# A change to a kernel

A Trainium2 kernel in Tile. Each change is traced through the code before it is run; then its result is given, and at the end why.

## The inputs

From the reference program:

~~~python
D_MODEL = 1024
BATCH = 1
SEQ = 256
DEPTH = 2
EPS = 1e-6
ROPE_THETA = 500000.0
POOL_GROUPS = 4
POOL_WINDOWS = (2, 4, 8, 16)
POOL_GROUP_DIM = D_MODEL // 8
POOL_WIDTH = POOL_GROUPS * POOL_GROUP_DIM
NSA_HEADS = D_MODEL // 128
NSA_KV_GROUPS = 2
NSA_HEAD_DIM = 64
NSA_ROT_DIM = NSA_HEAD_DIM // 4
NSA_WIDTH = NSA_HEADS * NSA_HEAD_DIM
NSA_KV_WIDTH = NSA_KV_GROUPS * NSA_HEAD_DIM
CMP_BLOCK = 32
CMP_STRIDE = 16
SEL_BLOCK = 64
SEL_TOPK = 16
WINDOW = 512
Q_BLOCK = 128
GLA_HEADS = 4
GLA_DK = D_MODEL // 16
GLA_DV = D_MODEL // 8
GLA_GATE_RANK = 16
GLA_TAU = 16.0
GLA_CHUNK = 64
GLA_WIDTH = GLA_HEADS * GLA_DV
N_BRANCHES = 3
BRANCH_WIDTH = D_MODEL // 2
D_FF = 4 * D_MODEL
PLE_DIM = 256
IN_SIZES = (POOL_WIDTH, NSA_WIDTH, 6 * NSA_KV_WIDTH, 3 * NSA_HEADS, GLA_HEADS * GLA_DK, GLA_HEADS * GLA_DK, GLA_WIDTH, GLA_GATE_RANK, GLA_WIDTH, N_BRANCHES * D_MODEL)
IN_WIDTH = sum(IN_SIZES)
kernel_name = "hybrid_pool_nsa_gla_gated_merge"
~~~

The reference program's inputs, by name, type and shape:

~~~text
x: float32 [1, 256, 1024]
p: float32 [2, 1, 256, 256]
positions: int32 [1, 256]
norm_mix: float32 [2, 1024]
w_in: float32 [2, 1024, 6440]
pool_w: float32 [2, 4, 128, 128]
pool_scale: float32 [2, 512]
cmp_pos_k: float32 [2, 32, 64]
cmp_w_k: float32 [2, 2048, 64]
cmp_pos_v: float32 [2, 32, 64]
cmp_w_v: float32 [2, 2048, 64]
gla_w_gate: float32 [2, 16, 256]
gla_b_gate: float32 [2, 256]
gla_norm: float32 [2, 128]
w_branch: float32 [2, 3, 512, 1024]
w_out: float32 [2, 1024, 1024]
norm_ffn: float32 [2, 1024]
w_ff1: float32 [2, 1024, 4096]
w_ff2: float32 [2, 4096, 1024]
norm_ple: float32 [2, 1024]
w_ple_gate: float32 [2, 1024, 1024]
w_ple_proj: float32 [2, 256, 1024]
norm_final: float32 [1024]
~~~

## The kernel

This version passes the check below. Parts that the changes do not touch are left out, as marked.

~~~python
import numpy as np
import concourse.bass as bass
import concourse.tile as tile
from concourse import mybir
F32 = mybir.dt.float32
F32R = mybir.dt.float32r
I32 = mybir.dt.int32
U32 = mybir.dt.uint32
AF = mybir.ActivationFunctionType
ALU = mybir.AluOpType
AX = mybir.AxisListType
PSUM = bass.MemoryType.PSUM
D = 1024
DEPTH = 2
EPS = 1e-6
NEG = -3.0e38
TAU_INV = 1.0 / 16.0
MAGIC = float(0x5F3759DF + 0x40000000 - 0x400000)
TWO_PI = 6.283185307179586
POOL_WINDOWS = (2, 4, 8, 16)
C_U, C_Q, C_KV, C_QK, C_V, C_AR, C_GM = 0, 512, 1024, 1816, 2328, 2840, 3368
K_ID, K_CAUS, K_GLA, K_CMP, K_SEL, K_INV, K_N = 0, 128, 256, 384, 416, 418, 426
RAW_BUFS = 3
HL_BUFS = 8
W_BUFS = 47
PREP_AHEAD = 5
LOAD_AHEAD = 4
LAST = 256
SEQ = "baqkvGuHIghi"
def _two_pi_parts():
    parts, rest = [], TWO_PI
    for lsb in (6, 15, 24):
        q = np.floor(rest * 2.0 ** lsb) / 2.0 ** lsb
        parts.append(float(q))
        rest -= q
    parts.append(float(np.float32(rest)))
    return parts
# ... lines 38 to 62 left out
    def __init__(self, src, slots=4, cols=512):
        self.src, self.slots, self.cols = src, slots, cols
        self.raw = None
        self.half = {}
class Group:
    quiet = False
    def __init__(self, unit, pairs, acc, first, last, post=None, cols=None):
        self.unit, self.pairs, self.acc, self.cols = unit, pairs, acc, cols or slice(0, unit.cols)
        self.first, self.last, self.post = first, last, post
class Columns:
    def __init__(self, unit, c, rhs, acc, first, last, post=None):
        self.unit, self.c, self.rhs, self.acc, self.first, self.last, self.post = unit, c, rhs, acc, first, last, post
class Hook:
    def __init__(self, fn):
        self.fn = fn
class Box:
    pass
def trunk(tc, x, p, positions, norm_mix, w_in, pool_w, pool_scale, cmp_pos_k, cmp_w_k, cmp_pos_v,
          cmp_w_v, gla_w_gate, gla_b_gate, gla_norm, w_branch, w_out, norm_ffn, w_ff1, w_ff2,
          norm_ple, w_ple_gate, w_ple_proj, norm_final, cst, pmat, out):
    nc = tc.nc
    mm = nc.tensor.matmul
    act = nc.scalar.activation
    tt = nc.vector.tensor_tensor
    ts = nc.vector.tensor_scalar
    stt = nc.vector.scalar_tensor_tensor
    from contextlib import ExitStack
    es = ExitStack()
    with es:
        cp = es.enter_context(tc.tile_pool(name="cp", bufs=1))
        wp = es.enter_context(tc.tile_pool(name="wp", bufs=W_BUFS))
        rp = es.enter_context(tc.tile_pool(name="rp", bufs=RAW_BUFS))
        hp = es.enter_context(tc.tile_pool(name="hp", bufs=HL_BUFS))
        gp = es.enter_context(tc.tile_pool(name="gp", bufs=1))
        sp = es.enter_context(tc.tile_pool(name="sp", bufs=2))
        pp = es.enter_context(tc.tile_pool(name="pp", bufs=8, space=PSUM))
        es.enter_context(tc.manual_schedule())
        serial = [0]
        def nm(s):
            serial[0] += 1
            return f"{s}{serial[0]}"
        def wt(dt=F32):
            return wp.tile([128, 512], dt, tag="w", name=nm("w"))
        def ps():
            return pp.tile([128, 512], F32, tag="ps", name=nm("ps"))
        def small(n, tag, bufs=2, dt=F32):
            return sp.tile([128, n], dt, tag=tag, name=nm(tag), bufs=bufs)
        load = nc.sync.dma_start
        h = [cp.tile([128, D], F32, name=f"h{t}") for t in range(2)]
        con = cp.tile([128, K_N], F32, name="con")
# ... lines 113 to 115 left out
        rst = cp.tile([128, 512], F32, name="rst")
        cols = cp.tile([128, 108], F32, name="cols")
        mixg = cp.tile([128, 16], F32, name="mixg")
        rope = cp.tile([128, 2, 2, 8], F32, name="rope")
        kbd = cp.tile([128, 32], F32, name="kbd")
        kbs = cp.tile([128, 64], F32R, name="kbs")
        final_gain = gp.tile([128, D], F32, name="final_gain")
        def gain(key, k):
            kind, i = key
            c = 8 * i + k
            return mixg[:, c:c + 1] if kind == "mix" else cols[:, {"ffn": 76, "ple": 92}[kind] + c:][:, 0:1]
        def prefetch(u):
            u.raw = rp.tile([128, u.slots, u.cols], F32, tag="raw", name=nm("raw"))
            if isinstance(u.src, list):
                for part, src in u.src:
                    load(u.raw[part], src)
            else:
                load(u.raw, u.src)
        def high(u, i):
            a, b = 2 * i, min(2 * i + 2, u.slots)
            hi = hp.tile([128, b - a, u.cols], F32R, tag="hi", name=nm("hi"))
            lo = hp.tile([128, b - a, u.cols], F32R, tag="lo", name=nm("lo"))
            act(hi, u.raw[:, a:b, :], AF.Copy)
            u.half[i] = (hi, lo)
        def low(u, i):
            a, b = 2 * i, min(2 * i + 2, u.slots)
            hi, lo = u.half[i]
            tt(lo, u.raw[:, a:b, :], hi.bitcast(F32), op=ALU.subtract)
        def newton(y, nh, tmp, engine=None, wide=False):
# ... lines 145 to 158 left out
        def square_half(s, t, c):
            junk = wt()
            act(junk, h[t][:, c * 512:(c + 1) * 512], AF.Square, scale=1.0 / 32, accum_out=s[:, c:c + 1])
            if c == 0:
                ts(s[:, 2:3], s[:, 0:1], EPS, None, op0=ALU.add)
        def rstd(s):
            ts(s[:, 3:4], s[:, 1:2], s[:, 2:3], -0.5, op0=ALU.add, op1=ALU.mult)
            newton(s[:, 4:5], s[:, 3:4], s[:, 5:6])
        def split_t(src, scale=1.0):
            q = ps()
            for k in range(4):
                nc.tensor.transpose(q[:, k * 128:(k + 1) * 128], src[:, k * 128:(k + 1) * 128], ident)
            return split(q, scale)
        def split(q, scale=1.0):
            hi, lo = wt(F32R), wt(F32R)
            act(hi, q, AF.Copy, scale=scale)
            if scale == 1.0:
                tt(lo, q, hi.bitcast(F32), op=ALU.subtract)
            else:
                stt(lo, q, scale, hi.bitcast(F32), op0=ALU.mult, op1=ALU.subtract)
            return hi, lo
        aT = {}
        rms, half_rms = {}, {}
        def turned(t, c):
            q = ps()
            for k in range(4):
                nc.tensor.transpose(q[:, k * 128:(k + 1) * 128], h[t][:, c * 512 + k * 128:c * 512 + (k + 1) * 128], ident)
            return q
        def gained(q, key, c, out):
            for part in range(2):
                for k in range(4):
                    src, g = q[:, k * 128:(k + 1) * 128], gain(key, 4 * c + k)
                    if part == 0:
                        act(out(0, k), src, AF.Copy, scale=g)
                    else:
                        stt(out(1, k), src, g, out(0, k).bitcast(F32), op0=ALU.mult, op1=ALU.subtract)
        def norm_t(t, key, cs=(0, 1), early=()):
            for c in cs:
                parts = wt(F32R), wt(F32R)
                aT.setdefault((key, t), []).append(parts)
                gained(early[0] if early else turned(t, c), key, c, lambda part, k: parts[part][:, k * 128:(k + 1) * 128])
        def norm_x(t, key, X):
            for c in range(2):
                gained(turned(t, c), key, c,
                       lambda part, k: X[4 * c + k][:, (2 * part + t) * 128:(2 * part + t + 1) * 128])
        def norm_s(t, key):
            s = small(8, "st", 6)
            for c in range(2):
                square_half(s, t, c)
            rstd(s)
            if key[0] == "ffn":
                tt(s[:, 6:7], s[:, 4:5], s[:, 4:5], op=ALU.mult)
            else:
                ts(s[:, 6:7], s[:, 4:5], 0.5, None, op0=ALU.mult)
            rms[key, t] = s[:, 4:5]
            half_rms[key, t] = s[:, 6:7]
        def lhs_of(parts, k):
            hi, lo = parts[k // 4]
            s = slice((k % 4) * 128, (k % 4) * 128 + 128)
            return hi[:, s], lo[:, s]
        sides = []
        def start(name, gen):
            sides.append([name, gen, 0])
        def pump():
            for s in sides:
                s[2] -= 1
            for s in list(sides):
                if s[2] <= 0:
                    sides.remove(s)
                    try:
                        s[2] = next(s[1]) or 1
                        sides.append(s)
                    except StopIteration:
                        pass
                    return
        def finish(name):
            for s in list(sides):
                if s[0] == name:
                    for _ in s[1]:
                        pass
                    sides.remove(s)
        items = []
        units = []
        def unit(src, slots=4, cols_=512):
            return Unit(src, slots, cols_)
        def col_unit(w, r0, c0, n):
            return unit(w[r0:r0 + 512, c0:c0 + n].rearrange("(k p) n -> p k n", p=128), 4, n)
        def rows_of(key):
            return lambda t, k: lhs_of(aT[key, t], k)
        def chunk(key, us, post, n=512, ts_=(0, 1), kts=8):
            res = []
            for t in ts_:
                box = Box()
                gs = []
                for j, u in enumerate(us):
                    pairs = [(s, (lambda t=t, k=4 * j + s: lhs_of(aT[key, t], k))) for s in range(4)]
                    gs.append(Group(u, pairs, (box, n), j == 0, j == len(us) - 1,
                                    (lambda t=t, b=box: post(t, b.ps)) if j == len(us) - 1 else None))
                res.append(gs)
            return res
        def rope_setup():
            pf = small(2, "posf", 1)
            nc.vector.tensor_copy(pf, pi_)
            inv = con[:, K_INV:K_INV + 8]
            b = [small(16, f"rp{i}", 1) for i in range(5)]
# ... lines 264 to 269 left out
            def nearest(dst, src):
                ts(dst, src, 1.0 / TWO_PI, big, op0=ALU.mult, op1=ALU.add)
                ts(dst, dst, big, None, op0=ALU.subtract)
            def less(k, part):
                stt(r, k, -part, r, op0=ALU.mult, op1=ALU.add)
# ... lines 275 to 296 left out
        def rotate(xv, t):
            tmp = wt().rearrange("p (a n c j) -> p a n c j", a=4, n=8, c=2)
            xr = xv[:, :, 0:16].rearrange("p n (c j) -> p n c j", c=2)
            for a in range(2):
                tt(tmp[:, a], xr, rope[:, t, a][:, None, None, :].to_broadcast([128, 8, 2, 8]), op=ALU.mult)
            tt(xr[:, :, 0], tmp[:, 0, :, 0], tmp[:, 1, :, 1], op=ALU.subtract)
            tt(xr[:, :, 1], tmp[:, 0, :, 1], tmp[:, 1, :, 0], op=ALU.add)
        def pool_gen(L, i):
# ... lines 305 to 311 left out
            for gpair in range(2):
                q = ps()
                for gg in range(2):
                    g = 2 * gpair + gg
                    c = slice(g * 128, (g + 1) * 128)
                    o = gg * 256
                    mm(q[:, o:o + 128], L.u[0][:, c], pmt[0][:, c], start=True, stop=True)
                    mm(q[:, o + 128:o + 256], L.u[0][:, c], pmt[1][:, c], start=True, stop=False)
                    mm(q[:, o + 128:o + 256], L.u[1][:, c], pmt[2][:, c], start=False, stop=True)
                s = wt()
                act(s, q, AF.Copy)
# ... lines 323 to 325 left out
            for t in range(2):
                q = ps()
                for g in range(4):
                    o = (g % 2) * 256 + t * 128
                    mm(q[:, g * 128:(g + 1) * 128], pw[:, g * 128:(g + 1) * 128], pooled[g // 2][:, o:o + 128],
                       start=True, stop=True)
                s = wt()
                sc = cols[:, i * 4:(i + 1) * 4][:, :, None].to_broadcast([128, 4, 128])
# ... lines 334 to 336 left out
        def att_gen(L, i):
# ... lines 338 to 343 left out
            for t in range(2):
                nc.gpsimd.memset(pbd[t], 0.0)
            kz = [(wt(F32R), wt(F32R)) for _ in range(2)]
            for g in range(2):
                for part in kz[g]:
                    nc.gpsimd.memset(part[(1 - g) * 64:(2 - g) * 64].bitcast(F32), 0.0)
            yield 2
            xs = [wt() for _ in range(2)]
            xv = [xt.rearrange("p (l v g n) -> p l v g n", l=8, v=2, g=2) for xt in xs]
            for a in range(2):
                nc.gpsimd.memset(xv[a][:, :, :, :, 15:16], 0.0)
            for kv in range(2):
                src = (L.k, L.v)[kv]
# ... lines 357 to 363 left out
                for r in range(2):
                    P = slice(64 * r, 64 * r + 64)
# ... lines 366 to 382 left out
            for g in range(2):
                G = slice(g * 64, g * 64 + 64)
# ... lines 385 to 387 left out
            q = ps()
            for l in range(16):
                mm(q[:, 0:64], wkv[l // 4][:, l % 4, :], xs[l // 8][:, (l % 8) * 64:(l % 8 + 1) * 64],
                   start=(l == 0), stop=(l == 15))
            nc.vector.tensor_copy(kbd[0:64, 0:16], q[0:64, 0:16])
            kk = small(16, "kk", 1)
            nc.vector.tensor_copy(kk[0:64], q[0:64, 16:32])
            vT = small(128, "vT", 1)
            nc.vector.tensor_copy(vT[64:128].rearrange("p (i e) -> p i e", i=4),
                                  q[64:128, 32:64][:, None, :].to_broadcast([64, 4, 32]))
            yield 1
            q = ps()
            nc.tensor.transpose(q[:, 0:64], vT[64:128, :], ident[64:128, 64:128])
            q2 = ps()
            mm(q2[64:128, 0:16], ident[0:64, 0:64], kk[0:64], start=True, stop=True)
            nc.vector.tensor_copy(kbd[64:128, 16:32], q2[64:128, 0:16])
            for part in range(2):
                dst = kbs[:, part * 32:(part + 1) * 32]
                if part == 0:
                    nc.vector.tensor_copy(dst, kbd)
                else:
                    tt(dst, kbd, kbs[:, 0:32].bitcast(F32), op=ALU.subtract)
            vbd = small(128, "vbd", 1)
            tt(vbd.rearrange("p (n d) -> p n d", n=2), q[:, 0:64][:, None, :].to_broadcast([128, 2, 64]),
               con[:, K_SEL:K_SEL + 2][:, :, None].to_broadcast([128, 2, 64]), op=ALU.mult)
            yield 2
            sums = [small(16, "sums", 2) for _ in range(2)]
            def weigh(ev, sm, th):
                ts(sm, sm, 1e-30, None, op0=ALU.max)
                nc.vector.reciprocal(sm, sm)
                stt(sm, th, 1.0, sm, op0=ALU.add, op1=ALU.mult)
                tt(ev, ev, sm[..., None].to_broadcast(list(ev.shape)), op=ALU.mult)
            ce = []
            for t in range(2):
                q = ps()
                for a in range(4):
                    A, o = slice(a * 128, (a + 1) * 128), q[:, a * 32:(a + 1) * 32]
                    mm(o, qT[t][0][:, A], kbs[:, 0:32], start=True, stop=False)
                    mm(o, qT[t][0][:, A], kbs[:, 32:64], start=False, stop=False)
                    mm(o, qT[t][1][:, A], kbs[:, 0:32], start=False, stop=True)
                e = small(128, "ce", 2)
                ev = e.rearrange("p (n c) -> p n c", n=8)
                tt(ev, q[:, 0:128].rearrange("p (n c) -> p n c", n=8),
                   con[:, K_CMP + 16 * t:K_CMP + 16 * (t + 1)][:, None, :].to_broadcast([128, 8, 16]), op=ALU.add)
                mx = small(8, "cmx", 2)
                nc.vector.tensor_reduce(mx, ev, axis=AX.X, op=ALU.max)
                ts(mx, mx, 0.5 * NEG, None, op0=ALU.max)
                tt(ev, ev, mx[:, :, None].to_broadcast([128, 8, 16]), op=ALU.subtract)
                act(e, e, AF.Exp)
                sm = small(8, "csm", 2)
                nc.vector.tensor_reduce(sm, ev, axis=AX.X, op=ALU.add)
                weigh(e.rearrange("p (i g c) -> p i g c", i=4, g=2), sm.rearrange("p (i g) -> p i g", i=4),
                      L.gate[t].rearrange("p (g i j) -> p i g j", g=2, j=3)[:, :, :, 0])
                ce.append(e)
                yield 5
            yield 1
            q = ps()
            for t in range(2):
                nc.tensor.transpose(q[:, t * 128:(t + 1) * 128], ce[t], ident)
            oT = []
            for t in range(2):
                for a in range(4):
                    nc.vector.tensor_copy(pbd[t][32 * a:32 * a + 32, a * 128:(a + 1) * 128],
                                          q[32 * a:32 * a + 32, t * 128:(t + 1) * 128])
                yield 1
            work = [(0, g, (2 * a, 2 * a + 1)) for a in range(2) for g in range(2)]
            work += [(1, g, (a,)) for a in range(4) for g in range(2)]
            st = [None] * len(work)
            def scores(n):
                t, g, hs = work[n]
                nk = 128 * (t + 1)
                q = ps()
                for a, hd in enumerate(hs):
                    o = q[:, a * 256:(a + 1) * 256].rearrange("p (b k) -> p b k", b=2) if t == 0 else q
                    A = slice(hd * 128, (hd + 1) * 128)
                    kh, kl = (k.rearrange("p (b k) -> p b k", b=2)[:, :, 0:128] if t == 0 else k for k in kz[g])
                    mm(o, qT[t][0][:, A], kh, start=True, stop=False)
                    mm(o, qT[t][0][:, A], kl, start=False, stop=False)
                    mm(o, qT[t][1][:, A], kh, start=False, stop=True)
                na = 512 // nk
                qv = q.rearrange("p (a k) -> p a k", a=na)
                dv = qv[:, :, nk - 128:nk]
                tt(dv, dv, causal[:, None, :].to_broadcast([128, na, 128]), op=ALU.add)
                mx = small(4, "mx", 4)
                nc.vector.tensor_reduce(mx[:, 0:na], qv, axis=AX.X, op=ALU.max, negate=True)
                e = wt()
                c = (g * 4 + hs[0]) * 2
                for a in range(na):
                    act(e[:, a * nk:(a + 1) * nk], q[:, a * nk:(a + 1) * nk], AF.Exp, bias=mx[:, a:a + 1],
                        accum_out=sums[t][:, c + a:c + a + 1])
                th = L.gate[t].rearrange("p (n j) -> p n j", j=3)[:, g * 4 + hs[0]:g * 4 + hs[-1] + 1, 1:3]
                weigh(e.rearrange("p (n b k) -> p n b k", n=len(hs), b=2),
                      sums[t][:, c:c + na].rearrange("p (n b) -> p n b", b=2), th)
                st[n] = e
            def turn(n):
                e = st[n]
                q = ps()
                for a in range(4):
                    nc.tensor.transpose(q[:, a * 128:(a + 1) * 128], e[:, a * 128:(a + 1) * 128], ident)
                s = wt()
                if n % 2:
                    act(s, q, AF.Copy)
                else:
                    nc.vector.tensor_copy(s, q)
                st[n] = s
            L.yB = []
            def mix(n):
                t, _, hs = work[n]
                if n in (0, 4):
                    oT.append(ps())
                    mm(oT[t], vbd, pbd[t], start=True, stop=False)
                o = oT[t][:, hs[0] * 128:(hs[-1] + 1) * 128]
                end = n + 2 == len(work) or work[n + 2][0] != t
                for br in range(2):
                    for b in range(t + 1):
                        for g in range(2):
                            G = slice(g * 64, (g + 1) * 64)
                            s = st[n + g].rearrange("p (n b k) -> p n b k", b=2, k=128)
                            rhs = s[:, :, br] if t == 0 else s[:, br, b]
                            mm(o[G].rearrange("p (n k) -> p n k", k=128) if t == 0 else o[G],
                               L.v[b][:, 256 + br * 128 + g * 64:256 + br * 128 + (g + 1) * 64], rhs,
                               start=False, stop=end and br == 1 and b == t)
                st[n] = st[n + 1] = None
                if end:
                    L.yB.append([split(oT[t], 0.5)])
            la, lb = 2, 4
            for n in range(len(work) + lb + 1):
                if n > lb and (n - lb) % 2:
                    mix(n - lb - 1)
                if la <= n < len(work) + la:
                    turn(n - la)
                if n < len(work):
                    scores(n)
                yield 3
        def gla_gen(L, i):
            wg, al = small(256, "wg", 1), small(256, "al", 1)
            nc.gpsimd.memset(wg, 0.0)
            nc.gpsimd.memset(al, 0.0)
            load(wg[0:16], gla_w_gate[i])
            gn = small(128, "gn", 1)
            load(gn, gla_norm[i].partition_broadcast(128))
            AT = []
            for t in range(2):
                a = wt()
                nc.gpsimd.memset(a, 0.0)
                AT.append(a)
            q = ps()
            for t in range(2):
                nc.tensor.transpose(q[0:16, t * 128:(t + 1) * 128], L.a[t], ident)
            nc.vector.tensor_copy(al[0:16], q[0:16, 0:256])
            yield 2
            q = ps()
            for b in range(2):
                mm(q[:, b * 256:(b + 1) * 256], wg[:, b * 128:(b + 1) * 128], al, start=True, stop=True)
            z = wt()
            for b in range(2):
                ts(z[:, b * 256:(b + 1) * 256], q[:, b * 256:(b + 1) * 256], cols[:, 8 + 2 * i + b:9 + 2 * i + b], None,
                   op0=ALU.add)
            e = wt()
            act(e, z, AF.Abs)
            act(e, e, AF.Exp, scale=-1.0)
            act(e, e, AF.Ln, bias=1.0)
            stt(z, z, 0.0, e, op0=ALU.min, op1=ALU.subtract)
            cs = wt()
            nc.vector.tensor_tensor_scan(cs, rst, z, 0.0, op0=ALU.mult, op1=ALU.add)
            yield 6
            csv = cs.rearrange("p (c n) -> p c n", n=64)
            dd = wt()
            tt(dd.rearrange("p (c n) -> p c n", n=64), csv[:, :, 63:64].to_broadcast([128, 8, 64]), csv, op=ALU.subtract)
            e1, e2 = wt(), wt()
            act(e1, cs, AF.Exp, scale=TAU_INV)
            act(e2, cs, AF.Exp, scale=-TAU_INV)
            act(dd, dd, AF.Exp, scale=TAU_INV)
            bl = small(8, "bl", 1)
            act(bl, csv[:, :, 63], AF.Exp, scale=TAU_INV)
            yield 6
            qs, kt = wt(), wt()
            k_s = [wt() for _ in range(2)]
            for par in range(2):
                nc.gpsimd.memset(k_s[par][(1 - par) * 64:(2 - par) * 64], 0.0)
            for half in range(2):
                q = ps()
                for b in range(2):
                    for t in range(2):
                        c = half * 256 + b * 128
                        nc.tensor.transpose(q[:, b * 256 + t * 128:b * 256 + (t + 1) * 128], L.qk[t][:, c:c + 128], ident)
                if half == 0:
                    stt(qs, q, 0.125, e1, op0=ALU.mult, op1=ALU.mult)
                else:
                    for par in range(2):
                        B = slice(par * 64, par * 64 + 64)
                        tt(k_s[par][B], q[B], e2[B], op=ALU.mult)
                    tt(kt, q, dd, op=ALU.mult)
                yield 2
            yield 4
            q = ps()
            for t in range(2):
                for b in range(2):
                    nc.tensor.transpose(q[:, t * 256 + b * 128:t * 256 + (b + 1) * 128],
                                        kt[:, b * 256 + t * 128:b * 256 + (t + 1) * 128], ident)
            ktt = [wt() for _ in range(2)]
            for par in range(2):
                R = slice(par * 64, par * 64 + 64)
                nc.gpsimd.memset(ktt[par][(1 - par) * 64:(2 - par) * 64], 0.0)
                nc.vector.tensor_copy(ktt[par][R], q[R])
            yield 5
            for par in range(2):
                q = ps()
                for t in range(2):
                    for b in range(2):
                        c = b * 256 + t * 128
                        o = (t * 2 + b) * 128
                        mm(q[:, o:o + 128], k_s[par][:, c:c + 128], qs[:, c:c + 128], start=True, stop=True)
                nc.vector.copy_predicated(AT[par].rearrange("p (n k) -> p n k", n=4),
                                          glam[:, None, :].to_broadcast([128, 4, 128]),
                                          q.rearrange("p (n k) -> p n k", n=4))
                yield 6
            state = [wt() for _ in range(3)]
            for c in range(3):
                nc.gpsimd.memset(state[c], 0.0)
            for c in range(3):
                t = c // 2
                q = ps()
                for b in range(2):
                    mm(q[:, b * 256:(b + 1) * 256], ktt[c % 2][:, t * 256 + b * 128:t * 256 + (b + 1) * 128],
                       L.vg[t][:, b * 256:(b + 1) * 256], start=True, stop=True)
                for hd in range(4):
                    b = hd // 2
                    B = slice((hd % 2) * 64, (hd % 2) * 64 + 64)
                    V = slice(hd * 128, (hd + 1) * 128)
                    u = q[B, V]
                    if c == 0:
                        nc.vector.tensor_copy(state[0][B, V], u)
                    else:
                        stt(state[c][B, V], state[c - 1][B, V], bl[B, b * 4 + c:b * 4 + c + 1], u,
                            op0=ALU.mult, op1=ALU.add)
                yield 1
            yield 2
            gss = small(32, "gss", 1)
            os_ = []
            for t in range(2):
                q = ps()
                for hd in range(4):
                    V = slice(hd * 128, (hd + 1) * 128)
                    b = hd // 2
                    A = AT[hd % 2][:, (t * 2 + b) * 128:(t * 2 + b + 1) * 128]
                    for c in range(2):
                        mm(q[c * 64:c * 64 + 64, V], A[:, c * 64:c * 64 + 64], L.vg[t][:, V], start=True, stop=(2 * t + c == 0))
                    for c in range(2):
                        if 2 * t + c > 0:
                            mm(q[c * 64:c * 64 + 64, V], qs[:, b * 256 + t * 128 + c * 64:b * 256 + t * 128 + c * 64 + 64],
                               state[2 * t + c - 1][:, V], start=False, stop=True)
                sq = wt()
                act(sq, q, AF.Square)
                nc.vector.tensor_reduce(gss[:, t * 4:(t + 1) * 4], sq.rearrange("p (n d) -> p n d", n=4), axis=AX.X, op=ALU.add)
                os_.append(q)
                yield 2
            g0, g1, g2, g3 = (gss[:, a * 8:(a + 1) * 8] for a in range(4))
            ts(g0, g0, 1.0 / 128, EPS, op0=ALU.mult, op1=ALU.add)
            ts(g1, g0, -0.5, None, op0=ALU.mult)
            newton(g2, g1, g3, wide=True)
            ys = []
            for t in range(2):
                wv_ = L.rw[t].rearrange("p (n d) -> p n d", n=4)
                stt(wv_, wv_, rms[("mix", i), t], gn[:, None, :].to_broadcast([128, 4, 128]), op0=ALU.mult, op1=ALU.mult)
                y = wt()
                for hd in range(4):
                    V = slice(hd * 128, (hd + 1) * 128)
                    stt(y[:, V], os_[t][:, V], g2[:, t * 4 + hd:t * 4 + hd + 1], L.rw[t][:, V], op0=ALU.mult, op1=ALU.mult)
                ys.append(y)
                yield 1
            L.yC = []
            for t in range(2):
                L.yC.append([split_t(ys[t], 0.5)])
                yield 3
        def emb_gen(L, i):
            s = wt()
            load(s.rearrange("q (t c) -> q t c", t=2), p[i, 0].rearrange("(t q) c -> q t c", q=128))
            yield 5
            q = ps()
            for t in range(2):
                for k in range(2):
                    c = slice(t * 256 + k * 128, t * 256 + (k + 1) * 128)
                    nc.tensor.transpose(q[:, c], s[:, c], ident)
            L.pT = split(q)
        def layer(i):
            L = Box()
            L.u, L.q, L.k, L.v, L.gate = [None] * 2, [None] * 2, [None] * 2, [None] * 2, [None] * 2
            L.a, L.rw, L.qk, L.vg = [None] * 2, [None] * 2, [None] * 2, [None] * 2
            L.T = {}
            L.f = {}
            kmix, kffn, kple = ("mix", i), ("ffn", i), ("ple", i)
            def hook(fn, *a):
                items.append(Hook(lambda: fn(*a)))
            def two(w, c0, n=512):
                return [col_unit(w, 0, c0, n), col_unit(w, 512, c0, n)]
            def post_q(t, q):
                s = wt()
                act(s.rearrange("p (i g d) -> p g i d", i=4, g=2), q.rearrange("p (g i d) -> p g i d", i=4, g=2), AF.Copy,
                    scale=rms[kmix, t])
                L.q[t] = s
            def post_kv1(t, q):
                L.k[t], L.v[t] = wt(), wt()
                for dst, c, e in ((L.k[t], 0, act), (L.v[t], 128, None)):
                    o4 = dst[:, 0:256].rearrange("p (g u d) -> p g u d", g=2, u=2)
                    i4 = q[:, c:c + 128].rearrange("p (g d) -> p g d", g=2)[:, :, None, :].to_broadcast([128, 2, 2, 64])
                    if e is act:
                        act(o4, i4, AF.Copy, scale=rms[kmix, t])
                        act(dst[:, 256:384], q[:, c + 256:c + 384], AF.Copy, scale=rms[kmix, t])
                    else:
                        ts(o4, i4, rms[kmix, t], None, op0=ALU.mult)
                        ts(dst[:, 256:384], q[:, c + 256:c + 384], rms[kmix, t], None, op0=ALU.mult)
            def post_kv2(t, q):
                act(L.k[t][:, 384:512], q[:, 0:128], AF.Copy, scale=rms[kmix, t])
                ts(L.v[t][:, 384:512], q[:, 128:256], rms[kmix, t], None, op0=ALU.mult)
                finish("rope")
                L.gate[t] = small(24, "gate", 2)
                act(L.gate[t], q[:, 256:280], AF.Tanh, scale=half_rms[kmix, t])
                rotate(L.q[t].rearrange("p (n d) -> p n d", n=8), t)
                rotate(L.k[t].rearrange("p (n d) -> p n d", n=8), t)
                if t == 1:
                    start("att", att_gen(L, i))
            def post_u(t, q):
                L.u[t] = wt()
                act(L.u[t], q, AF.Copy, scale=rms[kmix, t])
                if t == 1:
                    start("pool", pool_gen(L, i))
            got = set()
            def ready(c, t):
                got.add((c, t))
                if len(got) == 8:
                    start("gla", gla_gen(L, i))
            def post_ar1(t, q):
                L.a[t] = small(16, "a", 2)
                ts(L.a[t], q[:, 0:16], rms[kmix, t], None, op0=ALU.mult)
                L.rw[t] = L.rw[t] or wt()
                act(L.rw[t][:, 0:248], q[:, 16:264], AF.Tanh, scale=half_rms[kmix, t])
                stt(L.rw[t][:, 0:248], L.rw[t][:, 0:248], 1.0, q[:, 16:264], op0=ALU.add, op1=ALU.mult)
                ready("a", t)
            def post_ar2(t, q):
                L.rw[t] = L.rw[t] or wt()
                act(L.rw[t][:, 248:512], q[:, 0:264], AF.Tanh, scale=half_rms[kmix, t])
                stt(L.rw[t][:, 248:512], L.rw[t][:, 248:512], 1.0, q[:, 0:264], op0=ALU.add, op1=ALU.mult)
                ready("b", t)
            def post_qk(t, q):
                L.qk[t] = wt()
                ts(L.qk[t], q, rms[kmix, t], None, op0=ALU.mult)
                ready("q", t)
            def post_v(t, q):
                L.vg[t] = wt()
                act(L.vg[t], q, AF.Copy, scale=rms[kmix, t])
                ready("v", t)
            def post_gm(br, n):
                def f(t, q):
                    L.T[br, t, n] = wt()
                    act(L.T[br, t, n], q, AF.Tanh, scale=half_rms[kmix, t])
                return f
            wi = w_in[i]
            cq = chunk(kmix, two(wi, C_Q), post_q)
            ck = chunk(kmix, two(wi, C_KV), post_kv1)
            if i == 0:
                hook(norm_t, 0, kmix, (0,))
                early = []
                hook(lambda: early.append(turned(0, 1)))
                first = cq[0][0]
                items.append(Group(first.unit, first.pairs[:3], first.acc, True, False))
                items[-1].quiet = True
                hook(norm_t, 1, kmix, (0,))
                hook(norm_t, 0, kmix, (1,), early)
                items.append(Group(first.unit, first.pairs[3:], first.acc, False, False))
                items.append(cq[1][0])
                hook(lambda: need(units[1], 1))
                hook(norm_t, 1, kmix, (1,))
                hook(norm_s, 0, kmix)
                items.append(cq[0][1])
                hook(lambda: need(units[3], 1))
                hook(norm_s, 1, kmix)
                items.append(cq[1][1])
                items.extend(ck[0])
                cq[1] = []
            else:
                items.append(cq[0][0])
                hook(norm_s, 0, kmix)
                items.extend([cq[0][1], ck[0][0]])
                hook(norm_t, 1, kmix)
                items.append(ck[0][1])
                items.append(cq[1].pop(0))
                hook(norm_s, 1, kmix)
            hook(lambda: start("emb", emb_gen(L, i)))
            if i == 0:
                hook(lambda: late_start())
            items.extend(cq[1] + ck[1])
            feeds = {"k": (C_KV + 512, 280, post_kv2), "u": (C_U, 512, post_u), "a": (C_AR, 264, post_ar1),
                     "b": (C_AR + 264, 264, post_ar2), "q": (C_QK, 512, post_qk), "v": (C_V, 512, post_v)}
            def feed(c):
                c0, n, post = feeds[c]
                for gs in chunk(kmix, two(wi, c0, n), post, n):
                    items.extend(gs)
            def gm(br, ns=(0, 1)):
                for n in ns:
                    for gs in chunk(kmix, two(wi, C_GM + br * D + n * 512), post_gm(br, n)):
                        items.extend(gs)
            def branch(br, name, attr, first, ns=(0, 1)):
                for n in ns:
                    if br == 1:
                        wr = w_branch[i, br][:, n * 512:(n + 1) * 512].rearrange("(g i d) n -> g d i n", g=2, i=4)
                        u = unit([(slice(g * 64, g * 64 + 64), wr[g]) for g in range(2)])
                    else:
                        u = col_unit(w_branch[i, br], 0, n * 512, 512)
                    for t in range(2):
                        box = Box()
                        def post(t=t, n=n, box=box):
                            T = L.T[br, t, n]
                            stt(T, T, 1.0, box.ps, op0=ALU.add, op1=ALU.mult)
                            if first:
                                L.T["m", t, n] = T
                            else:
                                m = L.T["m", t, n]
                                tt(m, m, T, op=ALU.add)
                        pairs = [(s, (lambda t=t, s=s: lhs_of(getattr(L, attr)[t], s))) for s in range(4)]
                        items.append(Group(u, pairs, (box, 512), True, True, post))
            for c in SEQ:
                if c in feeds:
                    feed(c)
                elif c in "GHI":
                    gm("GHI".index(c))
                elif c == "g":
                    hook(finish, "pool")
                    branch(0, "pool", "yA", True)
                elif c == "h":
                    hook(finish, "att")
# ... lines 819 to 824 left out
            def merge_t(n, t):
                L.mT[t, n] = split_t(L.T["m", t, n], 0.5)
            wu = {(kh, n): col_unit(w_out[i], kh * 512, n * 512, 512) for kh in range(2) for n in range(2)}
            wbox = {(t, n): Box() for t in range(2) for n in range(2)}
            def out_group(kh, t, n):
                pairs = [(s, (lambda s=s: (L.mT[t, kh][0][:, s * 128:(s + 1) * 128],
                                           L.mT[t, kh][1][:, s * 128:(s + 1) * 128]))) for s in range(4)]
                def post():
                    hv = h[t][:, n * 512:(n + 1) * 512]
                    tt(hv, wbox[t, n].ps, hv, op=ALU.add)
                items.append(Group(wu[kh, n], pairs, (wbox[t, n], 512), kh == 0, kh == 1, post if kh == 1 else None))
# ... lines 836 to 851 left out
            X = []
# ... lines 853 to 855 left out
            for t in range(2):
                for n in range(2):
# ... lines 858 to 861 left out
                    def post(t=t, n=n, box=box):
                        L.pw[t, n] = wt()
                        act(L.pw[t, n], box.ps, AF.Copy, scale=0.5)
                    items.append(Group(pu, pairs, (box, 512), True, True))
                    evac.append(post)
                    items[-1].quiet = t * 2 + n <= 1
# ... lines 868 to 875 left out
                    def post(c=c, box=box):
                        q = box.ps
                        if c % 2 == 0:
                            L.z = wt()
                        z, zc = L.z, L.z[:, c % 2 * 256:c % 2 * 256 + 256]
                        act(zc, q[:, 256:512], AF.Copy)
                        tt(zc, zc, q[:, 0:256], op=ALU.add)
                        if c % 2:
                            stt(z, z, 0.0, z, op0=ALU.max, op1=ALU.mult)
                            L.f[j, c // 2] = split(z)
# ... lines 886 to 888 left out
            def ff2_group(j, t, n, u):
                def lhs(s):
                    o = s % 2 * 256 + t * 128
                    hi, lo = L.f[j, s // 2]
                    return hi[:, o:o + 128], lo[:, o:o + 128]
                def post():
                    hv = h[t][:, n * 512:(n + 1) * 512]
                    stt(hv, ybox[t, n].ps, half_rms[kffn, t], hv, op0=ALU.mult, op1=ALU.add)
                items.append(Group(u, [(s, (lambda s=s: lhs(s))) for s in range(4)], (ybox[t, n], 512), j == 0, j == 7,
                                   post if j == 7 else None))
# ... lines 899 to 913 left out
            def post_g(n):
                def f(t, q):
                    s = wt()
                    act(s, q, AF.Tanh, scale=half_rms[kple, t])
                    stt(s, s, 1.0, L.pw[t, n], op0=ALU.add, op1=ALU.mult)
                    hv = h[t][:, n * 512:(n + 1) * 512]
                    tt(hv, hv, s, op=ALU.add)
                return f
            def post_last(t, c0, n, box):
                s = wt()[:, 0:n]
                cc = slice(c0, c0 + n)
                act(s, box.ps, AF.Tanh, scale=half_rms[kple, t])
                if t == 1 and c0 + n == D:
# ... lines 927 to 939 left out
                if t == 0:
                    nc.gpsimd.tensor_tensor(y, hv, gain, op=ALU.mult)
                elif c0 + n < D:
                    tt(y, hv, gain, op=ALU.mult)
# ... lines 944 to 952 left out
                if t == 0:
                    g = nc.gpsimd
                    newton(r, nh, tmp, g)
                    g.tensor_scalar(fin[0][1], fin[0][1], r, None, op0=ALU.mult)
# ... lines 957 to 969 left out
            else:
                gg = [[None, None], [None, None]]
                for t in range(2):
                    for n in range(2):
                        gg[n][t] = []
                        parts = [(0, 512)] if (t, n) != (1, 1) else [(0, LAST), (LAST, 512 - LAST)]
                        for o, w in parts:
                            box = Box()
                            for j, u in enumerate(gu[n]):
                                pairs = [(s, (lambda t=t, k=4 * j + s: lhs_of(aT[kple, t], k))) for s in range(4)]
                                post = (lambda t=t, c=n * 512 + o, w=w, b=box: post_last(t, c, w, b)) if j else None
                                gg[n][t].append(Group(u, pairs, (box, w), j == 0, j == 1, post, slice(o, o + w)))
            items.append(gg[0][0][0])
            hook(norm_s, 0, kple)
# ... lines 984 to 1008 left out
        def raw_free():
            if loaded < RAW_BUFS:
                return True
            u = units[loaded - RAW_BUFS]
            return n_lo > where[id(u), u.slots // 2 - 1]
        def fetch(n):
            nonlocal loaded
            while loaded < min(len(units), n + LOAD_AHEAD + 1) and raw_free():
                prefetch(units[loaded])
                loaded += 1
        def next_low():
            nonlocal n_lo
            if n_lo < n_hi:
                low(*halves[n_lo])
                n_lo += 1
        def next_high(n):
            nonlocal n_hi, live
            if n_hi < len(halves) and live < HL_BUFS:
                u = halves[n_hi][0]
                if place[id(u)] < loaded and place[id(u)] <= n + PREP_AHEAD:
                    high(*halves[n_hi])
                    n_hi += 1
                    live += 1
        def step(n):
            next_low()
            next_high(n)
            fetch(n)
        def need(u, i):
            while n_lo <= where[id(u), i]:
                fetch(place[id(u)])
                next_high(place[id(u)])
                next_low()
# ... lines 1041 to 1043 left out
        u0.raw = rp.tile([128, 4, 512], F32, tag="raw", name=nm("raw"))
        u1 = units[1]
        u1.raw = rp.tile([128, 4, 512], F32, tag="raw", name=nm("raw"))
        def rows_in(t, c):
            load(h[t][:, c * 512:(c + 1) * 512], x[0, t * 128:(t + 1) * 128, c * 512:(c + 1) * 512])
        def half_in(u, c):
            load(u.raw[:, 2 * c:2 * c + 2, :], u.src[:, 2 * c:2 * c + 2, :])
# ... lines 1051 to 1072 left out
        nc.tensor.transpose(q[:, 0:16], mixr[0:16, 0:128], ident[0:16, 0:16])
        nc.vector.tensor_copy(mixg, q[:, 0:16])
        nc.gpsimd.memset(kbd, 0.0)
        nc.gpsimd.memset(rst, 1.0)
        nc.gpsimd.memset(rst.rearrange("p (c n) -> p c n", n=64)[:, :, 0:1], 0.0)
        next_high(0)
        next_low()
        def late_start():
            q = ps()
            nc.tensor.transpose(q[:, 0:108], rows[0:108, 0:128], ident[0:108, 0:108])
            nc.vector.tensor_copy(cols, q[:, 0:108])
            start("rope", rope_setup())
        at = -1
        for it in items:
# ... lines 1087 to 1094 left out
            if isinstance(it, Columns):
                cc = slice(it.c * 128, (it.c + 1) * 128)
                for s in range(4):
                    need(it.unit, s // 2)
# ... lines 1099 to 1101 left out
                    if s == 0:
                        mm(box.ps, wh, x, start=it.first, stop=False)
                    mm(box.ps[:, 0:256], wl, x[:, 0:256], start=False, stop=False)
                    if s > 0:
                        mm(box.ps, wh, x, start=False, stop=(it.last and s == 3))
                step(at)
                pump()
            else:
                last = len(it.pairs) - 1
                for j, (slot, lhs) in enumerate(it.pairs):
# ... lines 1112 to 1114 left out
                    ah, al = lhs()
                    mm(box.ps, ah, wh, start=(it.first and j == 0), stop=False)
                    mm(box.ps, ah, wl, start=False, stop=False)
                    mm(box.ps, al, wh, start=False, stop=(it.last and j == last))
                    if j % 2 == 1:
                        if not it.quiet:
# ... lines 1121 to 1127 left out
_INS = ["x", "p", "positions", "norm_mix", "w_in", "pool_w", "pool_scale", "cmp_pos_k", "cmp_w_k", "cmp_pos_v",
        "cmp_w_v", "gla_w_gate", "gla_b_gate", "gla_norm", "w_branch", "w_out", "norm_ffn", "w_ff1", "w_ff2",
        "norm_ple", "w_ple_gate", "w_ple_proj", "norm_final"]
def kernel(**inputs):
# ... lines 1132 to 1137 left out
    args = [nc.dram_tensor(n, a.shape, mybir.dt.from_np(a.dtype), kind="ExternalInput").ap() for n, a in arrays.items()]
    res = nc.dram_tensor("out_h", (1, 256, D), F32, kind="ExternalOutput").ap()
# ... lines 1140 to 1144 left out
~~~

## The check

Each version is built for the chip and then run in the instruction-level simulator with its race detector on. The run must end, and the outputs must be finite and agree with the reference within bounds. A version can fail by a data race, a semaphore race, a deadlock, NaN or inf, wrong values, a read of memory that it has not written, or a refusal by the build. The simulator fills memory that was never written with NaN and refuses most reads of bytes that still belong to an earlier tile. Tile gives a tile its slot at its first write; tiles of one tag take their slots in the order in which the code first writes them, while other ready work may be reordered; a deadlock over slots is found when the kernel is built.

## Change 1, to the kernel above

~~~diff
--- before.py
+++ after.py
@@ -585,11 +585,8 @@
                 for b in range(2):
                     nc.tensor.transpose(q[:, t * 256 + b * 128:t * 256 + (b + 1) * 128],
                                         kt[:, b * 256 + t * 128:b * 256 + (t + 1) * 128], ident)
-            ktt = [wt() for _ in range(2)]
-            for par in range(2):
-                R = slice(par * 64, par * 64 + 64)
-                nc.gpsimd.memset(ktt[par][(1 - par) * 64:(2 - par) * 64], 0.0)
-                nc.vector.tensor_copy(ktt[par][R], q[R])
+            ktt = wt()
+            nc.vector.tensor_copy(ktt, q)
             yield 5
             for par in range(2):
                 q = ps()
@@ -605,17 +602,20 @@
             state = [wt() for _ in range(3)]
             for c in range(3):
                 nc.gpsimd.memset(state[c], 0.0)
+            q = [ps(), ps()]
             for c in range(3):
-                t = c // 2
-                q = ps()
-                for b in range(2):
-                    mm(q[:, b * 256:(b + 1) * 256], ktt[c % 2][:, t * 256 + b * 128:t * 256 + (b + 1) * 128],
-                       L.vg[t][:, b * 256:(b + 1) * 256], start=True, stop=True)
+                t, R = c // 2, slice((c % 2) * 64, (c % 2) * 64 + 64)
+                for hd in range(4):
+                    o = c // 2 * 256 + hd // 2 * 128
+                    mm(q[c % 2][(hd % 2) * 64:(hd % 2) * 64 + 64, o:o + 128],
+                       ktt[R, t * 256 + hd * 64:t * 256 + (hd + 1) * 64], L.vg[t][R, hd * 128:(hd + 1) * 128],
+                       start=True, stop=True)
+            for c in range(3):
                 for hd in range(4):
                     b = hd // 2
                     B = slice((hd % 2) * 64, (hd % 2) * 64 + 64)
                     V = slice(hd * 128, (hd + 1) * 128)
-                    u = q[B, V]
+                    u = q[c % 2][B, c // 2 * 256 + b * 128:c // 2 * 256 + b * 128 + 128]
                     if c == 0:
                         nc.vector.tensor_copy(state[0][B, V], u)
                     else:
~~~

### Trace

1. The diff, hunk by hunk.
- Hunk 1: the two half-zeroed `ktt[par]` tiles become one tile `ktt = wt()` (tag "w"), filled by one full copy from `q`. Two GpSimd memsets and one "w" allocation go.
- Hunk 2a: `q = [ps(), ps()]` (tag "ps", 8 slots) replaces one `ps()` per chunk. Twelve matmuls with K=64, M=64, N=128 replace six with K=128, M=128, N=256. Operand partitions `R` are 0:64 or 64:128.
- Hunk 2b: the state update moves to a second loop, and `u` reads `q[c % 2][B, c // 2 * 256 + b * 128 : +128]`.

2. Is all of `ktt` written before it is read? The four transposes write `q[:, t * 256 + b * 128:...]` for t, b in {0,1}, so columns 0:128, 128:256, 256:384 and 384:512 on all 128 partitions. `nc.vector.tensor_copy(ktt, q)` then reads written PSUM only, with one PSUM input, and writes all [128, 512] of `ktt`. Vector may read PSUM and write SBUF. Closed by the four column ranges.

3. Layout of `ktt`. `kt` has partition = feature within block b (two heads × 64) and column `b * 256 + t * 128 + token`. After the transpose, partition = token within tile t and column = `t * 256 + b * 128 + feature`. Head hd has b = hd // 2 and feature (hd % 2) * 64 + d, so its column is t·256 + hd·64 + d. This equals the new slice `t * 256 + hd * 64`. The largest is t=1, hd=3: 448:512, in bounds.

4. What the old code computed. `ktt[par]` kept tokens `par * 64:+64` and zeroed the other half, so the K=128 product summed over chunk c's 64 tokens. The output was `q[feature of block b, b * 256 + j]` with rhs `L.vg[t][:, b * 256:(b + 1) * 256]`. The read `q[B, V]` took head hd's keys against `L.vg` columns hd·128:+128, since hd·128 lies inside block b's 256 columns. The new matmul takes `ktt[R, head hd]` against `L.vg[t][R, hd * 128:(hd + 1) * 128]`, which is the same sum over the same 64 tokens without the zero terms.

5. The matmul loop by hand.
- c=0: t=0, R=0:64, tile q[0]. hd0 goes to partitions 0:64, columns 0:128. hd1 goes to 64:128, 0:128. hd2 goes to 0:64, 128:256. hd3 goes to 64:128, 128:256.
- c=1: t=0, R=64:128, tile q[1], the same four places, columns 0:256.
- c=2: t=1, R=0:64, tile q[0], o = 256 + 0 or 128, columns 256:512.
Shapes: lhsT [64, 64], rhs [64, 128], out [64, 128] fp32 inside one bank. Both operands start at the same partition, R.start.

6. Do the reads match the writes? `u = q[c % 2][B, c // 2 * 256 + b * 128:+128]` with B = (hd % 2)·64:+64 and b = hd // 2. For c=0, hd=3: q[0][64:128, 128:256], as written. For c=1, hd=2: q[1][0:64, 128:256], as written. For c=2, hd=3: q[0][64:128, 384:512], as written. q[1] columns 256:512 are never written, and no read has c odd with c // 2 = 1. No unwritten PSUM is read.

7. Can row tiles collide in a bank? The Trainium skill, "PSUM — Partial Sum Buffer", states that different row tiles must not write one bank at once, while column tiles may share a bank on disjoint partitions. Bank q[0] gets c=0 and c=2, both with R=0:64, row position 0. Bank q[1] gets only c=1, row position 64. Each bank therefore sees one row tile from these matmuls, and the two tiles are live together, so they hold distinct banks. The line `q[c % 2]` paired with `R = slice((c % 2) * 64, ...)` closes it.

8. Are the tile positions legal? The Trainium skill, "TensorE: Matmul & The Clock Gate", states that the row position follows the operands' start partition and the column position the output's start partition, each at 0/32/64/96. The four positions used are (0,0), (0,64), (64,0) and (64,64), all within that set. The dtypes are plain F32 on both operands: `ktt` and `L.vg[t]` come from `wt()`.

9. Written-bits. Every new matmul has `start=True, stop=True` and overwrites its own region. A later start in q[0], such as hd2 after hd0 on quadrants 0–1, clears bits and leaves data. Nothing accumulates onto those regions afterwards, and Vector reads data regardless of bits. The sums survive.

10. Neighbours on TensorE. Before the first new matmul stand main-stream matmuls into their own `box.ps` tiles. After c=2 come, past `yield 1`, main-stream matmuls again into other live tiles. Could a freed bank be rewritten by another row tile while in flight? q[0] and q[1] are released only after their Vector readers, which wait on the matmuls. The earlier holder of each slot is released after all its accessors before the first new write. Slot release orders both ends.

11. PE write against Vector read in one bank. All twelve matmuls are written before the first read of `u`, with no yield between them. The read of q[0] for c=0 shares a bank with the c=2 writes. Tile tracks same-bank pairs of two engines within a tensor, so the read waits for those writes. The matmuls need nothing from the state updates, so no cycle forms.

12. Waits lost with the removed block. The memsets ordered only GpSimd → PE on `ktt[par]`, tiles that no longer exist. The new chain is transposes → copy → matmuls, all through tile accesses. The kernel has no hand-written semaphore here.

13. PSUM slots. Before, one `q` was live per chunk across `yield 1`. Now q[0] is live until the c=2 reads, two yields later, and q[1] until the c=1 reads, one yield later. Further on, the same generator holds two tiles in `os_` across yields and adds a third in `split_t`, so gla's own peak does not rise. The total number of `ps()` calls drops by one, and the yields are unchanged, so the interleave with `att_gen` and the main stream stays the same. The live count at these two yields rises by up to two against 8 slots. The main-loop lines that allocate `box.ps` and call `pump` are partly left out, so that count cannot be formed. Tag "w" holds one tile fewer.

14. The name `q` is a list in these loops. It is rebound by `q = ps()` in the `os_` loop, and it is local to the generator. `t` is not used in the second loop. `stt` keeps one PSUM input, with `state[c - 1][B, V]` and `bl[B, ...]` starting on the same partition.

15. Weighing. Layout, values, coverage and written-bits all close, and no fault is certain from the printed lines. The riskiest new access is the pair of row-tile matmul streams into PSUM, closed by `q[c % 2]` giving each value of `R` its own bank. The remaining possibility is slot pressure on "ps" from q[0] and q[1] living across yields, which the printed lines do not show to exceed 8. The version is expected to pass.

Verdict before the run: it passes the check (chance of passing: 82 in 100).

### Result

The version passed the check. It also gave the right result on a Trainium2 chip.

## Why change 1 passed

A near version failed with a data race:

~~~text
PsumBankConflict: PSUM bank conflict (core 0): PE WRITE(ps350_1719) and the earlier PE WRITE(ps350_1719) both use PSUM bank 2, partitions 0-31, and nothing orders them: the earlier instruction is PE instruction #790 and engine PE is only synchronized with PE instructions through #732. PSUM collision: two Tensor Engine matmuls from different row tiles (stationary operands at SBUF partitions 0 and 64, tiling mode 64x64) write the same PSUM bank quadrant (partitions 0-63 and 0-63) without ordering. The PE array runs different row tiles of one tiling mode concurrently; on trn2 this is NRT error 1004 (PSUM_COLLISION) at 4 or more fp32 columns per matmul and silently wrong sums at 1-2 columns.
[cut]
~~~

From that version to this one:

~~~diff
--- before.py
+++ after.py
@@ -607,6 +607,6 @@
                 t, R = c // 2, slice((c % 2) * 64, (c % 2) * 64 + 64)
                 for hd in range(4):
-                    o = c % 2 * 256 + hd // 2 * 128
-                    mm(q[c // 2][(hd % 2) * 64:(hd % 2) * 64 + 64, o:o + 128],
+                    o = c // 2 * 256 + hd // 2 * 128
+                    mm(q[c % 2][(hd % 2) * 64:(hd % 2) * 64 + 64, o:o + 128],
                        ktt[R, t * 256 + hd * 64:t * 256 + (hd + 1) * 64], L.vg[t][R, hd * 128:(hd + 1) * 128],
                        start=True, stop=True)
@@ -616,5 +616,5 @@
                     B = slice((hd % 2) * 64, (hd % 2) * 64 + 64)
                     V = slice(hd * 128, (hd + 1) * 128)
-                    u = q[c // 2][B, c % 2 * 256 + b * 128:c % 2 * 256 + b * 128 + 128]
+                    u = q[c % 2][B, c // 2 * 256 + b * 128:c // 2 * 256 + b * 128 + 128]
                     if c == 0:
                         nc.vector.tensor_copy(state[0][B, V], u)
~~~

The weak place is the state matmul loop in `gla_gen`. With the zeroed halves of `ktt` gone, each chunk contracts over 64 partitions, `R = slice((c % 2) * 64, (c % 2) * 64 + 64)`, so c=0 and c=2 run in the row tile at partition 0 and c=1 in the row tile at partition 64. The rule comes from the Trainium skill, "PSUM — Partial Sum Buffer", and the message repeats it: different row tiles of one tiling mode must not write one bank quadrant unordered. Disjoint columns do not help.

The near version chose the tile by `q[c // 2]`. Chunks 0 and 1 then shared `q[0]`: for hd=0, c=0 wrote partitions 0:64, columns 0:128, and c=1 wrote partitions 0:64, columns 256:384. That fits the message: one tile `ps350_1719`, bank 2, stationary operands at partitions 0 and 64, outputs on partitions 0-63 both times. Which heads form the pair is not named; outputs on partitions 0-63 from row tiles 0 and 64 mean an even hd of c=0 and an even hd of c=1.

This version picks the tile by `q[c % 2]`, the same parity that picks `R`, and moves `c // 2` into the column offset. `q[0]` gets only row 0, `q[1]` only row 64, and the read `u` follows the same map. The old code needed no guard, since its matmuls contracted over all 128 partitions.

The trace in hindsight. Step 7 decided it: it named the row-tile rule and closed it with `q[c % 2]` paired with `R`, the exact line the near version lacked. Step 13 holds two false statements. In the old code each chunk's `q` was last read before its `yield 1`, so it was not live across that yield. The `os_` tiles are last read in the loop that builds `ys`, before the first `split_t`, so `split_t` does not add a third tile to them. The generator's peak across yields was two tiles in `os_`, and the new pair does not exceed it.

Step 13 rested on left-out main-loop lines and left the count of live "ps" tiles against 8 slots open; the build and the finished run settle it, with no slot deadlock. Steps 10 and 11 rested on Tile's release and same-bank ordering rather than on printed kernel lines; the race detector reported nothing there. The correct result on the chip supports the layout and tile positions of steps 3 to 8.

To carry over. When a change replaces a zero-padded 128-partition contraction with matmuls on partition slices, list the operand start partition of every matmul per PSUM tile, and check that no bank quadrant is written from two row tiles of one tiling mode without ordering. Different columns of one bank do not separate them.
